# A change to a kernel

A Trainium2 kernel in Tile. Each change is traced through the code before it is run; then its result is given, and at the end why.

## The inputs

From the reference program:

~~~python
D_MODEL = 2048
BATCH = 1
SEQ = 512
DEPTH = 1
HEAD_DIM = 128
FOX_HEADS = 8
RET_HEADS = 8
FOX_WIDTH = FOX_HEADS * HEAD_DIM
RET_WIDTH = RET_HEADS * HEAD_DIM
N_BRANCH = 2
Q_BLOCK = 128
RET_CHUNK = 128
N_GROUPS = 4
EXPERTS_PER_GROUP = 8
N_EXPERTS = N_GROUPS * EXPERTS_PER_GROUP
TOP_K = 2
D_EXPERT = 512
EXPERT_BLOCK = 128
ROPE_BASE = 10000.0
EPS = 1e-6
IN_WIDTH = 3 * FOX_WIDTH + FOX_HEADS + 4 * RET_WIDTH + N_BRANCH * D_MODEL
kernel_name = 'fox_retnet_hier_moe_block'
_drawn_inputs = setup_inputs
def setup_inputs(seed: int = 0) -> dict:
    key = jax.random.key(seed)
    ks = jax.random.split(key, 20)
    f32 = jnp.float32
    nrm = lambda k, shape, scale: jax.random.normal(k, shape, f32) * scale
    x = jax.random.normal(ks[0], (BATCH, SEQ, D_MODEL), f32)
    offsets = jax.random.randint(ks[1], (BATCH, 1), 0, 1024, dtype=jnp.int32)
    positions = offsets + jnp.arange(SEQ, dtype=jnp.int32)[None, :]
    return {
        'x': x,
        'positions': positions,
        'norm_mix_w': 1.0 + nrm(ks[2], (DEPTH, D_MODEL), 0.02),
        'w_in': nrm(ks[3], (DEPTH, D_MODEL, IN_WIDTH), D_MODEL ** -0.5),
        'fox_b_f': 2.0 + nrm(ks[4], (DEPTH, FOX_HEADS), 0.1),
        'ret_gn_w': 1.0 + nrm(ks[5], (DEPTH, RET_WIDTH), 0.02),
        'w_branch': nrm(ks[6], (DEPTH, N_BRANCH, FOX_WIDTH, D_MODEL), FOX_WIDTH ** -0.5),
        'b_gate': nrm(ks[7], (DEPTH, N_BRANCH, D_MODEL), 0.01),
        'w_out': nrm(ks[8], (DEPTH, D_MODEL, D_MODEL), D_MODEL ** -0.5),
        'norm_ffn_w': 1.0 + nrm(ks[9], (DEPTH, D_MODEL), 0.02),
        'w_router_group': nrm(ks[10], (DEPTH, D_MODEL, N_GROUPS), D_MODEL ** -0.5),
        'b_router_group': nrm(ks[11], (DEPTH, N_GROUPS), 0.01),
        'w_router_expert': nrm(ks[12], (DEPTH, D_MODEL, N_EXPERTS), D_MODEL ** -0.5),
        'b_router_expert': nrm(ks[13], (DEPTH, N_EXPERTS), 0.01),
        'w1': nrm(ks[14], (DEPTH, N_EXPERTS, D_MODEL, D_EXPERT), D_MODEL ** -0.5),
        'w3': nrm(ks[15], (DEPTH, N_EXPERTS, D_MODEL, D_EXPERT), D_MODEL ** -0.5),
        'w2': nrm(ks[16], (DEPTH, N_EXPERTS, D_EXPERT, D_MODEL), D_EXPERT ** -0.5),
        'norm_final_w': 1.0 + nrm(ks[17], (D_MODEL,), 0.02),
    }
def setup_inputs(seed=0):
    import zlib
    import numpy as np
    out = dict(_drawn_inputs(seed))
    spreads = {}
    factors = {'ret_gn_w': 4.189,
     'b_gate': 8.0,
     'b_router_group': 22.255,
     'b_router_expert': 4.861,
     'norm_final_w': 7.997,
     'fox_b_f': 3.283,
     'norm_ffn_w': 3.441}
    for name, (base, spread) in spreads.items():
        noise = np.random.default_rng([zlib.crc32(name.encode()), seed]).standard_normal(out[name].shape)
        drawn = base * np.exp(spread * noise) if base else spread * noise
        out[name] = jnp.asarray(drawn.astype(out[name].dtype))
    for name, factor in factors.items():
        out[name] = (out[name] * factor).astype(out[name].dtype)
    return out
~~~

## The kernel

This version passes the check below. Parts that the changes do not touch are left out, as marked.

~~~python
import itertools
import math
from contextlib import ExitStack
import concourse.bass as bass
import concourse.tile as tile
from concourse import mybir
from concourse.bass import ds, IndirectOffsetOnAxis
from concourse.masks import make_identity
from concourse._compat import with_exitstack
F32 = mybir.dt.float32
F32R = mybir.dt.float32r
BF = mybir.dt.bfloat16
I32 = mybir.dt.int32
AF = mybir.ActivationFunctionType
OP = mybir.AluOpType
AX = mybir.AxisListType
PSUM = bass.MemoryType.PSUM
DRAM = bass.MemoryType.DRAM
P = 128
D = 2048
T = 512
NT = T // P
KT = D // P
H = 8
NG = 4
EPG = 8
NE = 32
DE = 512
SLOTS = 64
MAXBLK = 15
EPS = 1e-6
NEG = -1e30
ROPE_BASE = 10000.0
def units_a():
    u = []
    for q in range(2):
        u += [("fv", q, g) for g in range(4)]
# ... lines 38 to 49 left out
class Stream:
    def __init__(self, tc, raw, split):
        self.tc, self.nc, self.raw, self.split = tc, tc.nc, raw, split
        self.src, self.cur, self.half = None, None, 2
    def first(self, src):
        self.cur, self.half = self.raw.tile([P, 2, 2048], F32, name="wraw"), 0
        self.src = src
    def unit(self, src_of=None, after=None, whole=False):
        nc = self.nc
        if self.half == 2:
            self.cur, self.half = self.raw.tile([P, 2, 2048], F32, name="wraw"), 0
            nc.sync.dma_start(self.cur, src_of())
        w = self.cur[:, self.half, :]
        if whole:
            self.half += 1
            return w, None
        hl = self.split.tile([P, 2, 2048], F32R, name="whl")
        hi, lo = hl[:, 0], hl[:, 1]
        n = 2048
        if after is not None:
            with self.tc.issue_after(after[0]), self.tc.issue_after(after[1]):
                nc.scalar.copy(hi, w)
                nc.vector.tensor_sub(lo, w, hi.bitcast(F32))
            self.half += 1
            return hi, lo
        if self.src is not None:
            n = 512 if self.half == 0 else 2048
        for q in range(2048 // n):
            c = slice(q * n, (q + 1) * n)
            if self.src is not None:
                nc.sync.dma_start(w[:, c], self.src[:, self.half, c])
                if n < 2048:
                    self.fill(q)
            nc.scalar.copy(hi[:, c], w[:, c])
            nc.vector.tensor_sub(lo[:, c], w[:, c], hi[:, c].bitcast(F32))
        self.half += 1
        if self.half == 2:
            self.src = None
        return hi, lo
def bcast_rows(src, off, n):
    return bass.AP(tensor=src.tensor, offset=src.offset + off, ap=[[0, P], [1, n]])
def rsqrt(nc, pool, v, n):
    t = pool.tile([P, n], F32, name="rs_t")
    w = pool.tile([P, n], F32, name="rs_w")
# ... lines 94 to 96 left out
    for _ in range(3):
        if n == 1:
            nc.vector.scalar_tensor_tensor(t, w, v, w, op0=OP.mult, op1=OP.mult)
        else:
            nc.vector.tensor_mul(t, w, w)
            nc.vector.tensor_mul(t, t, v)
# ... lines 103 to 106 left out
def hybrid_block(ctx, tc, a, out):
    nc = tc.nc
    order = units_a()
    pool = lambda name, bufs=1, **k: tc.tile_pool(name=name, bufs=bufs, **k)
    hold = lambda name, bufs=1, **k: ctx.enter_context(pool(name, bufs, **k))
    def b3(ap, *shape):
        return ap.to_broadcast([P] + list(shape))
    ctx.enter_context(tc.manual_schedule(engines={mybir.EngineType.SP}))
    consts = hold("consts")
    small = hold("small", 3)
    dram = hold("dram", 1, space=DRAM)
    raw = hold("raw", 2)
    split = hold("split", 2)
    stream = Stream(tc, raw, split)
    pos = [0]
    def unit(kind, i, g=0, after=None):
        assert order[pos[0]] == (kind, i, g), (order[pos[0]], kind, i, g)
        k = pos[0]
        pos[0] += 1
        if k == 0:
            stream.first(a["wA"][0].rearrange("p (u n) -> p u n", u=2))
        return stream.unit(lambda: a["wA"][k // 2].rearrange("p (u n) -> p u n", u=2), after)
    nmw = consts.tile([P, KT], F32, name="nmw")
    nc.sync.dma_start(nmw, a["norm_mix_w"])
    ident = consts.tile([P, P], F32, name="ident")
    make_identity(nc, ident)
    nfw = consts.tile([P, KT], F32, name="nfw")
    nc.gpsimd.dma_start(nfw, a["norm_ffn_w"])
    NR = NG + NE
    gates_d = [[dram.tile([P, T], F32, name=f"gate{n}_{j}") for j in range(KT)] for n in range(2)]
    c_d = dram.tile([H, T], F32, name="c_d")
    ybuf = dram.tile([2 * T, D], F32, name="ybuf")
    scL = ExitStack()
    xin = scL.enter_context(pool("xload", 3, side="right"))
    scO = ExitStack()
    vp = scO.enter_context(pool("v", 8, reuse_waits="tile"))
    scX = ExitStack()
    xp = scX.enter_context(pool("xn", 1))
    xh = xp.tile([P, KT, T], F32R, name="xh")
    xl = xp.tile([P, KT, T], F32R, name="xl")
# ... lines 147 to 150 left out
    scT = ExitStack()
    ca = scT.enter_context(pool("ca", 1, reuse_waits="tile"))
    at = scT.enter_context(pool("at", 2, reuse_waits="tile"))
    def work(name, shape=(P, T), dtype=F32):
        return at.tile(list(shape), dtype, name=name, tag="work", bufs=6)
    rcol = ca.tile([P, NT], F32, name="rcol")
    rrow = ca.tile([P, T], F32, name="rrow")
    xts = {}
    def load_x(g, part=None):
        if g not in xts:
            xts[g] = xin.tile([P, 4, T], F32, name="xt")
        xt = xts[g]
        parts = range(4) if part is None else (part,)
        nc.sync.dma_start(xt[:, parts[0]:parts[-1] + 1], a["xT"][:, 4 * g + parts[0]:4 * g + parts[-1] + 1])
        for kk in parts:
            k = 4 * g + kk
            nc.scalar.activation(xh[:, k], xt[:, kk], AF.Copy, scale=nmw[:, k:k + 1])
            nc.vector.scalar_tensor_tensor(xl[:, k], xt[:, kk], nmw[:, k:k + 1], xh[:, k].bitcast(F32),
                                           op0=OP.mult, op1=OP.subtract)
    stream.fill = lambda q: load_x(0, q)
    def inv_rms():
        ss = small.tile([P, NT], F32, name="ss4")
        for t in range(NT):
            xt = xin.tile([P, D], F32, name="xt")
            nc.sync.dma_start(xt, a["x"][t * P:(t + 1) * P])
            nc.scalar.activation(xt, xt, AF.Square, accum_out=ss[:, t:t + 1])
        nc.vector.tensor_scalar(ss, ss, 1.0 / D, EPS, op0=OP.mult, op1=OP.add)
        nc.vector.tensor_copy(rcol, rsqrt(nc, small, ss, NT))
        rr = psT.tile([P, NT, P], F32, name="pt")
        for t in range(NT):
            nc.tensor.matmul(rr[:, t], rcol[:, t:t + 1].to_broadcast([P, P]), ident, start=True, stop=True)
        nc.scalar.copy(rrow, rr.rearrange("p a b -> p (a b)"))
    def proj_T(kind, i):
        hi, lo = unit(kind, i)
        acc = pj.tile([P, T], F32, name="acc")
        for k in range(KT):
            wh, wl = hi[:, k * P:(k + 1) * P], lo[:, k * P:(k + 1) * P]
            nc.tensor.matmul(acc, wh, xh[:, k], start=(k == 0), stop=False)
            nc.tensor.matmul(acc, wh, xl[:, k], start=False, stop=False)
            nc.tensor.matmul(acc, wl, xh[:, k], start=False, stop=(k == KT - 1))
        return acc
    def proj_V(kind, q):
        v = [vp.tile([P, T], F32, name="v") for _ in range(NT)]
        accs = [pj.tile([P, T], F32, name="acc") for _ in range(NT)]
# ... lines 195 to 212 left out
    cq = ca.tile([P, NT, H], F32, name="cq")
    def decay():
        wf = xin.tile([P, KT, H], F32, name="wf", bufs=1)
        nc.gpsimd.dma_start(wf, a["w_f"])
        wfs = xin.tile([P, KT, 40], F32R, name="wfs", bufs=1)
# ... lines 218 to 222 left out
        acc = pj.tile([P, T], F32, name="acc")
# ... lines 224 to 226 left out
        bf = ca.tile([H, 1], F32, name="bf")
# ... lines 228 to 243 left out
        pt = psT.tile([P, 4, P], F32, name="pt")
# ... lines 245 to 247 left out
    zero = at.tile([P, P], F32, name="zero", bufs=1)
    nc.gpsimd.memset(zero, 0.0)
    def fox_head(h, v):
        acc = proj_T("fq", h)
        qT = at.tile([P, T], F32, name="qT")
        nc.vector.scalar_tensor_tensor(qT, acc, 1.0 / math.sqrt(P), rrow, op0=OP.mult, op1=OP.mult)
        acc = proj_T("fk", h)
        kT = at.tile([P, T], F32, name="kT")
        nc.vector.tensor_mul(kT, acc, rrow)
        ck = at.tile([P, T], F32, name="ck", bufs=1)
        nc.gpsimd.dma_start(ck, bcast_rows(c_d, h * T, T))
        po = psT.tile([P, 4, P], F32, name="pt")
        hs = slice((h % 4) * P, (h % 4 + 1) * P)
        for t in range(NT):
            n = (t + 1) * P
            ts_ = slice(t * P, n)
            S = psS.tile([P, T], F32, name="S")
# ... lines 265 to 270 left out
            mx = small.tile([P, 1], F32, name="mx")
            nc.vector.reduce_max(mx, s[:, :n], axis=AX.X)
            nm = small.tile([P, 1], F32, name="nm")
            nc.vector.tensor_scalar_mul(nm, mx, -1.0)
            sm = small.tile([P, 1], F32, name="sm")
            nc.scalar.activation(s[:, :n], s[:, :n], AF.Exp, bias=nm, accum_out=sm)
            rs = small.tile([P, 1], F32, name="rs")
            nc.vector.reciprocal(rs, sm)
            nc.vector.tensor_scalar_mul(s[:, :n], s[:, :n], rs)
            pp = psS.tile([P, T], F32, name="S")
# ... lines 281 to 291 left out
    def rope_tables():
        cst = ca.tile([P, 2], F32, name="cst")
# ... lines 294 to 297 left out
        kk = work("kk")
        cos = ca.tile([P, T], F32, name="cos")
        sin = ca.tile([P, T], F32, name="sin")
# ... lines 301 to 303 left out
        nc.vector.tensor_scalar(kk, kk, 12582912.0, None, op0=OP.subtract)
# ... lines 305 to 316 left out
    def rotate(acc, cos, sin, name):
        sw = work("sw")
        nc.scalar.copy(sw[0:64], acc[64:128])
        nc.scalar.copy(sw[64:128], acc[0:64])
        r = at.tile([P, T], F32, name=name)
        nc.vector.tensor_mul(r, acc, cos)
        nc.gpsimd.tensor_mul(sw, sw, sin)
        nc.vector.tensor_add(r, r, sw)
        return r
    def ret_head(h, v, cos, sin, gnw):
        qr = rotate(proj_T("rq", h), cos, sin, "qT")
        kr = rotate(proj_T("rk", h), cos, sin, "kT")
        acc = proj_T("rg", h)
# ... lines 330 to 334 left out
        dec = at.tile([P, T], F32, name="ck", bufs=1)
        nc.gpsimd.dma_start(dec, a["decay"][h])
        W = []
        for j in range(NT):
            n = T - j * P
            S = psS.tile([P, T], F32, name="S")
# ... lines 341 to 344 left out
        po = psT.tile([P, 4, P], F32, name="pt")
# ... lines 346 to 350 left out
        st = small.tile([P, NT, 6], F32, name="st")
        mv = small.tile([P, NT, 2], F32, name="mv")
# ... lines 353 to 355 left out
        ve = small.tile([P, NT], F32, name="ve")
        nc.vector.tensor_scalar(ve, mv[:, :, 1], EPS, None, op0=OP.add)
        r = rsqrt(nc, small, ve, NT)
        on = work("on", (P, NT, P))
# ... lines 360 to 362 left out
        pp = psS.tile([P, T], F32, name="S")
# ... lines 364 to 368 left out
    scA = ExitStack()
    o_pool = scA.enter_context(pool("oT", 1, side="right", reuse_waits="tile"))
    oT = [o_pool.tile([P, T], F32, name=f"oT{i}") for i in range(2 * H)]
    for q in range(2):
# ... lines 373 to 377 left out
    gnw = ca.tile([P, H], F32, name="gnw")
# ... lines 379 to 383 left out
    bg = ca.tile([P, 2, KT], F32, name="bg")
# ... lines 385 to 393 left out
    def split_o(pl, tag, i):
        oh.append(pl.tile([P, T], F32R, name=f"oh{i}", tag=tag))
        ol.append(pl.tile([P, T], F32R, name=f"ol{i}", tag=tag))
        hi = nc.scalar.copy(oh[i], oT[i])
        lo = nc.vector.tensor_sub(ol[i], oT[i], oh[i].bitcast(F32))
        return lo.ins, hi.ins
# ... lines 400 to 402 left out
    scX.close()
    os_pool = scO.enter_context(pool("os", 2 * (2 * H - NT), reuse_waits="tile"))
    done = []
    for i in range(NT, 2 * H):
        done.append(split_o(os_pool, "os", i))
    scA.close()
    scM = ExitStack()
    mp = scM.enter_context(pool("mT", 1, side="right", reuse_waits="tile"))
    mh = [mp.tile([P, T], F32R, name=f"mh{j}") for j in range(KT)]
    ml = [mp.tile([P, T], F32R, name=f"ml{j}") for j in range(KT)]
    with pool("mtmp", 2, reuse_waits="tile") as mt:
        for j in range(KT):
            hi, lo = unit("br", j, after=done[3] if j == 1 else None)
            gs, bs = [], []
            for n in range(2):
                g = mt.tile([P, T], F32, name=f"g{n}")
                nc.gpsimd.dma_start(g, gates_d[n][j])
                gs.append(g)
                b = pj.tile([P, T], F32, name="acc")
# ... lines 422 to 433 left out
    scO.close()
    hp = hold("h3", 1, reuse_waits="tile")
    h3 = [hp.tile([P, NT, D], BF, name=f"h3_{i}") for i in range(3)]
    rp = [hold("route", 1, reuse_waits="tile")]
    ones = rp[0].tile([P, P], BF, name="ones")
    nc.gpsimd.memset(ones, 1.0)
    upper = rp[0].tile([P, P], BF, name="upper")
    nc.gpsimd.affine_select(upper, ones, pattern=[[1, P]], compare_op=OP.is_gt, fill=0.0, base=0,
                            channel_multiplier=-1)
    slot1 = rp[0].tile([P, 2, SLOTS], F32, name="slot1")
    nc.gpsimd.iota(slot1, pattern=[[0, 2], [1, SLOTS]], base=1, channel_multiplier=0,
                   allow_small_or_imprecise_dtypes=True)
    rev = rp[0].tile([P, EPG], F32, name="rev")
    nc.gpsimd.iota(rev, pattern=[[-1, EPG]], base=EPG, channel_multiplier=0,
                   allow_small_or_imprecise_dtypes=True)
    br = rp[0].tile([P, NR], F32, name="br")
    nc.gpsimd.dma_start(br, bcast_rows(a["b_router"], 0, NR))
    tok2 = rp[0].tile([P, NT], F32, name="tok2")
    nc.gpsimd.iota(tok2, pattern=[[2 * P, NT]], base=0, channel_multiplier=0,
                   allow_small_or_imprecise_dtypes=True)
    par2 = rp[0].tile([P, NT], F32, name="par2")
    nc.gpsimd.iota(par2, pattern=[[0, NT]], base=0, channel_multiplier=2,
                   allow_small_or_imprecise_dtypes=True)
    aux = rp[0].tile([P, NT, 40], BF, name="aux")
    nc.gpsimd.memset(aux[:, :, 5:8], -4096.0)
    nc.gpsimd.tensor_copy(aux[:, :, 3], tok2)
    nc.gpsimd.tensor_copy(aux[:, :, 4], par2)
    ssh = rp[0].tile([P, NT, 4], F32, name="ssh")
    sum100 = rp[0].tile([P, NR], F32, name="sum100")
    nc.vector.tensor_add(sum100, ident[:, :NR], ident[:, 64:64 + NR])
    def f(name, *shape):
        return rp[0].tile([P] + list(shape), F32, name=name)
    with pool("wr", 1, reuse_waits="tile") as wrp, pool("ht", 2, reuse_waits="tile") as ht:
        wr = wrp.tile([P, KT, NR], F32, name="wr")
        nc.gpsimd.dma_start(wr, a["w_router"])
        nc.vector.tensor_mul(wr, wr, b3(nfw[:, :, None], KT, NR))
        wrs = wrp.tile([P, KT, 100], F32R, name="wrs")
        zr = ht.tile([P, KT, 28], F32, name="zr", tag="l1", bufs=1)
# ... lines 472 to 475 left out
        lg = [psT.tile([P, 2 * P], F32, name=f"lg{p}", tag="pt") for p in range(2)]
        lgs = ht.tile([P, T], F32, name="l1", bufs=1)
        for c in range(4):
            cs = slice(c * T, (c + 1) * T)
            accs = [pj.tile([P, T], F32, name="acc") for _ in range(NT)]
            hc = ht.tile([P, NT, T], F32, name="hc", bufs=1)
            nc.gpsimd.dma_start(hc, a["x"].rearrange("(t p) d -> p t d", p=P)[:, :, cs])
            def residual(t):
                nc.vector.tensor_add(hc[:, t], accs[t], hc[:, t])
            def squares(t):
                sq = ht.tile([P, T], BF, name="sq", bufs=1)
                nc.scalar.activation(sq, hc[:, t], AF.Square, accum_out=ssh[:, t, c:c + 1])
            def turned(blocks):
                pt = psS.tile([P, T], F32, name="S")
                for n, (k, t) in enumerate(blocks):
                    nc.tensor.transpose(pt[:, n * P:(n + 1) * P], hc[:, t, k * P:(k + 1) * P], ident)
                hh = ht.tile([P, T], F32R, name="hh")
                hl = ht.tile([P, T], F32R, name="hl")
                nc.scalar.copy(hh, pt)
                nc.vector.tensor_sub(hl, pt, hh.bitcast(F32))
                return hh, hl
            def logits(d, p, hh, hl):
                nc.tensor.matmul(lg[p][:100], wrs[:, d], hh, start=(d == 0), stop=False)
                nc.tensor.matmul(lg[p][:100], wrs[:, d], hl, start=False, stop=(d == KT - 1))
            def halves(a, i):
                return (x[:, 2 * i * P:(2 * i + 2) * P] for x in a)
            def pair_logits(p, parts):
                for n, hhl in enumerate(parts):
                    for i in range(2):
                        logits(4 * c + 2 * n + i, p, *halves(hhl, i))
                i = nc.scalar.copy(lgs[:100, 2 * p * P:(2 * p + 2) * P], lg[p][:100])
                for t in (2 * p, 2 * p + 1):
                    nc.tensor.matmul(pv[:, t], lgs[:100, t * P:(t + 1) * P], sum100[:100], start=True, stop=True)
                return i
            def pair(p):
                return [turned([(k, t) for k in (2 * n, 2 * n + 1) for t in (2 * p, 2 * p + 1)])
                        for n in range(2)]
            def split_h(t):
                nc.scalar.copy(h3[0][:, t, cs], hc[:, t])
                nc.gpsimd.tensor_sub(hc[:, t], hc[:, t], h3[0][:, t, cs])
                nc.scalar.copy(h3[1][:, t, cs], hc[:, t])
                nc.gpsimd.tensor_sub(h3[2][:, t, cs], hc[:, t], h3[1][:, t, cs])
            last = c == 3
            for g in range(4):
                hi, lo = unit("wo", c, g)
                for t in range(NT):
                    if last and g == 3 and t == 3:
                        residual(0), residual(1)
                        p01 = pair(0)
                    for kk in range(4):
                        k = 4 * g + kk
                        s = slice(t * P, (t + 1) * P)
                        wh, wl = hi[:, kk * T:(kk + 1) * T], lo[:, kk * T:(kk + 1) * T]
                        nc.tensor.matmul(accs[t], mh[k][:, s], wh, start=(k == 0), stop=False)
                        nc.tensor.matmul(accs[t], mh[k][:, s], wl, start=False, stop=False)
                        nc.tensor.matmul(accs[t], ml[k][:, s], wh, start=False, stop=(k == KT - 1))
            if last:
                residual(2), residual(3)
                p23 = pair(1)
                pv = psS.tile([P, NT, NR], F32, name="pv", tag="S")
                pair_logits(0, p01)
                logits_out = pair_logits(1, p23)
                for t in range(NT):
                    squares(t)
            else:
                for t in range(NT):
                    residual(t)
# ... lines 543 to 551 left out
        nc.vector.tensor_scalar(vh, vh, 1.0 / D, EPS, op0=OP.mult, op1=OP.add)
        rh = rsqrt(nc, rp[0], vh, NT)
        nc.vector.tensor_mul(L, pv, b3(rh[:, :, None], NT, NR))
        nc.vector.tensor_add(L, L, b3(br[:, None, :], NT, NR))
    scM.close()
    scP.close()
    scC = ExitStack()
    rp[0] = scC.enter_context(pool("route2", 1, reuse_waits="tile"))
    idb = rp[0].tile([P, P], BF, name="idb")
    nc.gpsimd.tensor_copy(idb, ident)
    fold = rp[0].tile([P, P], F32, name="fold")
    half = P // 2
    nc.vector.tensor_add(fold[:, :half], ident[:, :half], ident[:, half:])
    nc.vector.tensor_add(fold[:, half:], ident[:, :half], ident[:, half:])
    iota32 = rp[0].tile([P, NE], F32, name="iota32")
    nc.gpsimd.iota(iota32, pattern=[[1, NE]], base=0, channel_multiplier=0,
                   allow_small_or_imprecise_dtypes=True)
    def first_max(src, *n):
        def spread(x):
            return x.unsqueeze(len(n)).to_broadcast([P] + list(n))
        x = f"fm{len(tags)}"
        tags.append(x)
# ... lines 574 to 579 left out
        nc.vector.tensor_tensor(s, src, spread(m), op=OP.is_equal)
        nc.vector.tensor_mul(s, s, rv.to_broadcast([P] + list(n)))
        nc.vector.reduce_max(m2, s, axis=AX.X)
        nc.vector.tensor_tensor(oh, s, spread(m2), op=OP.is_equal)
        return m, oh
    tags, scr = [], {}
    LE = L[:, :, NG:].rearrange("p t (g j) -> p t g j", g=NG)
# ... lines 587 to 592 left out
    A = rp[0].tile([P, NT, NE], BF, name="A")
# ... lines 594 to 597 left out
    nc.vector.tensor_add(A, A1.rearrange("p t g j -> p t (g j)"), A2)
    psA = scC.enter_context(pool("psA", 2, space=PSUM))
    psG = scC.enter_context(pool("psG", 2, space=PSUM))
    psR = scC.enter_context(pool("psR", 2, space=PSUM))
    psY = scC.enter_context(pool("psY", 2, space=PSUM))
    rk = psY.tile([P, NT, NE], F32, name="rk", tag="y")
    for t in range(NT):
        for u in range(t):
            nc.tensor.matmul(rk[:, t], ones, A[:, u], start=(u == 0), stop=False)
        nc.tensor.matmul(rk[:, t], upper, A[:, t], start=(t == 0), stop=True)
    rank1 = f("rank1", NT, NE)
    nc.vector.scalar_tensor_tensor(rank1, rk, 1.0, A, op0=OP.add, op1=OP.mult)
    def split3(dst, src):
        r = f("s3", NT)
        nc.vector.tensor_copy(dst[:, :, 0], src)
        nc.vector.tensor_sub(r, src, dst[:, :, 0])
        nc.vector.tensor_copy(dst[:, :, 1], r)
        nc.vector.tensor_sub(dst[:, :, 2], r, dst[:, :, 1])
    split3(aux, rh)
    fwk = rp[0].tile([KT, P], F32, name="fwk")
    nc.gpsimd.dma_start(fwk, a["norm_final_w"].rearrange("o (k p) -> (o k) p", p=P))
    auxw = rp[0].tile([P, NT, 3], BF, name="auxw")
    cp = scC.enter_context(pool("cx", 2, reuse_waits="tile"))
    raw2 = scC.enter_context(pool("raw2", 2, reuse_waits="tile"))
    gathering = []
    def prep(rsel, is2, eng, late=False):
        S = cp.tile([P, NT, P], BF, name="S")
        for t in range(NT):
            i = eng.tensor_scalar(S[:, t], slot1.rearrange("p a b -> p (a b)"), rsel[:, t:t + 1], None,
                                  op0=OP.is_equal)
        gathering.append(i.ins)
        ax = psY.tile([P, 40], F32, name="ax", tag="y")
        for t in range(NT):
            nc.tensor.matmul(ax, S[:, t], aux[:, t], start=(t == 0), stop=(t == NT - 1))
        rs = cp.tile([P, 1], F32, name="rs", bufs=3)
        nc.vector.reduce_sum(rs, ax[:, 0:3], axis=AX.X)
        xs = cp.tile([P, KT, SLOTS], F32, name="xs")
        for g in range(2):
            ks = slice(8 * g, 8 * g + 8)
            gp = psG.tile([P, 8, SLOTS], F32, name="gp")
            for d in range(8):
                for t in range(NT):
                    for i in range(3):
                        nc.tensor.matmul(gp[:, d], h3[i][:, t, (8 * g + d) * P:(8 * g + d + 1) * P],
                                         S[:, t, :SLOTS], start=(t == 0 and i == 0),
                                         stop=(t == NT - 1 and i == 2))
            nc.vector.tensor_mul(xs[:, ks], gp, b3(nfw[:, ks, None], 8, SLOTS))
        if late:
            ws = psY.tile([P, 3], F32, name="ws", tag="y")
            for t in range(NT):
                nc.tensor.matmul(ws, S[:, t], auxw[:, t], start=(t == 0), stop=(t == NT - 1))
            wsl = cp.tile([P, 1], F32, name="wsl", bufs=1)
            nc.vector.reduce_sum(wsl, ws, axis=AX.X)
            sp = psR.tile([P, NT, P], F32, name="tr")
            for t in range(NT):
                nc.tensor.matmul(sp[:, t], S[:, t], idb, start=True, stop=True)
            sT = cp.tile([P, NT, P], F32R, name="sT", bufs=1)
            nc.scalar.copy(sT, sp)
            return xs, rs, (wsl, sT)
        ix = cp.tile([P, 1], F32, name="ix", bufs=3)
        idx = cp.tile([P, 1], I32, name="idx", bufs=3)
        nc.vector.reduce_sum(ix, ax[:, 3:6], axis=AX.X)
        nc.vector.scalar_tensor_tensor(idx, ix, 4096.0, is2(ax[:, 8:40]), op0=OP.add, op1=OP.add)
        return xs, rs, idx
    def halves_mm(acc, st, w, first, last):
        for m in range(2):
            nc.tensor.matmul(acc[m * SLOTS:(m + 1) * SLOTS], st, w[m], start=first, stop=last)
    def gemm1(blk, pieces):
        xs, rs, idx = blk
        acc = psA.tile([P, DE], F32, name="ab")
        for g in range(4):
            w = next(pieces)
            for kk in range(4):
                k = 4 * g + kk
                halves_mm(acc, xs[:, k], [w[:, m, kk * DE:(kk + 1) * DE] for m in range(2)],
                          k == 0, k == KT - 1)
        sb = cp.tile([P, DE], F32, name="ab", bufs=1)
        nc.scalar.activation(sb, acc, AF.Copy, scale=rs)
        tr = psR.tile([P, 4, P], F32, name="tr")
        for k in range(4):
            nc.tensor.transpose(tr[:, k], sb[:, k * P:(k + 1) * P], ident)
        sg = cp.tile([P, 4, SLOTS], F32, name="sg", bufs=1)
        nc.scalar.activation(sg, tr[:, :, :SLOTS], AF.Silu)
        gs = cp.tile([P, 4, SLOTS], F32, name="gs")
        last_ins.append(nc.vector.tensor_mul(gs, tr[:, :, SLOTS:], sg))
        return gs, idx
    last_ins = []
    yp = []
    def gemm2(blk, pieces, late=False):
        gs, idx = blk
        if late:
            wsl, sT = idx
            ys = yp[0].tile([P, D], F32R, name="ys")
        else:
            ysb = yp[0].tile([SLOTS, D], F32, name="ysb")
        for q in range(2):
            w = next(pieces)
            y = psY.tile([P, DE], F32, name="y")
            for k in range(4):
                halves_mm(y, gs[:, k], [w[:, m, k * DE:(k + 1) * DE] for m in range(2)], k == 0, k == 3)
            for m in range(2):
                ym = y[m * SLOTS:(m + 1) * SLOTS]
                cs = slice((2 * q + m) * DE, (2 * q + m + 1) * DE)
                if late:
                    yt = cp.tile([SLOTS, DE], F32, name="yt")
                    nc.scalar.activation(yt, ym, AF.Copy, scale=wsl[m * SLOTS:(m + 1) * SLOTS])
                    nc.scalar.copy(ys[:SLOTS, cs], yt)
                    nc.vector.tensor_sub(ys[SLOTS:, cs], yt, ys[:SLOTS, cs].bitcast(F32))
                elif m:
                    nc.vector.tensor_copy(ysb[:, cs], ym)
                else:
                    nc.scalar.copy(ysb[:, cs], ym)
        if late:
            return sT, ys
        nc.gpsimd.indirect_dma_start(
            out=ybuf, out_offset=IndirectOffsetOnAxis(ap=idx[:SLOTS, :1], axis=0),
            in_=ysb, in_offset=None, bounds_check=2 * T - 1, oob_is_err=False)
    loads = iter(itertools.cycle([raw, raw, split, split, raw2, raw2]))
    def piece_tile(pl):
        return pl.tile([P, 2, 2048], F32, name="wraw", tag="whl" if pl is split else "wraw")
    def w13(we, g):
        return we.rearrange("(m q) p (u n) -> m q u p n", m=3, u=2)[:2, g // 2, g % 2].rearrange("m p n -> p m n")
    def w2(we, q):
        return we[4 + q].rearrange("p (u n) -> p u n", u=2)
    def pieces_of(e, part):
        for i in range(2 if part else 4):
            w = piece_tile(next(loads))
            nc.sync.dma_start(w, (w2 if part else w13)(a["wM"][e], i))
            yield w
    def prep_e(e):
        return prep(rank1[:, :, e], lambda c: c[:, e:e + 1], nc.gpsimd if e else nc.vector, e == NE - 1)
    def extra_blocks():
        cnt = psY.tile([P, NE], F32, name="cnt", tag="y")
        for t in range(NT):
            nc.tensor.matmul(cnt, ones, A[:, t], start=(t == 0), stop=(t == NT - 1))
        nb, gt, en = f("nb", NE), f("gt", NE), f("en", NE)
        nc.vector.tensor_scalar(nb, cnt, float(SLOTS), None, op0=OP.is_gt)
        for i in range(2, T // SLOTS):
            nc.vector.tensor_scalar(gt, cnt, float(i * SLOTS), None, op0=OP.is_gt)
            nc.vector.tensor_add(nb, nb, gt)
        nc.vector.memset(gt, 1.0)
        nc.vector.tensor_tensor_scan(en, gt, nb, 0.0, op0=OP.mult, op1=OP.add)
        sta, it = f("sta", NE), f("it", 1)
        nc.vector.tensor_sub(sta, en, nb)
        nc.vector.memset(it, 0.0)
        nblk = rp[0].tile([P, 1], I32, name="nblk")
        nc.vector.tensor_copy(nblk, en[:, NE - 1:NE])
        eid = rp[0].tile([P, 1], I32, name="eid")
        return nblk, eid, sta, en, it
    def spread_fw():
        fw = yp[0].tile([P, D], F32, name="fw")
        for g in range(4):
            b = psR.tile([P, 4, P], F32, name="tr")
            for k in range(4):
                j = 4 * g + k
                nc.tensor.matmul(b[:, k], ident[:KT, j:j + 1].to_broadcast([KT, P]), fwk, start=True, stop=True)
            nc.scalar.copy(fw[:, g * T:(g + 1) * T], b.rearrange("p a b -> p (a b)"))
        return fw
    def mixing():
        def softmax_parts(src, m, n, name):
            s, z = f(name + "x", NT, n), f(name + "z", NT)
            nc.vector.tensor_sub(s, src, b3(m[:, :, None], NT, n))
            nc.scalar.activation(s, s, AF.Exp)
            nc.vector.reduce_sum(z, s, axis=AX.X)
            nc.vector.reciprocal(z, z)
            return s, z
        _, pg = softmax_parts(L[:, :, :NG], gm, NG, "pg")
        sel, es, m1 = LE2, f("es", NT, EPG), f("m1", NT)
        nc.vector.tensor_mul(sel, LE, ohg_b)
        nc.vector.reduce_sum(es, sel.rearrange("p t g j -> p t j g"), axis=AX.X)
        nc.vector.reduce_max(m1, es, axis=AX.X)
        pe, pz = softmax_parts(es, m1, EPG, "pe")
        nc.vector.tensor_mul(pe, pe, b3(pz[:, :, None], NT, EPG))
        wt, wsum = f("wt", 2, NT), f("wsum", NT)
        for n, one in enumerate((A1, A2.rearrange("p t (g j) -> p t g j", g=NG))):
            nc.vector.tensor_mul(sel, one, b3(pe[:, :, None, :], NT, NG, EPG))
            nc.vector.reduce_sum(wt[:, n], sel, axis=AX.XY)
        nc.vector.tensor_add(wsum, wt[:, 0], wt[:, 1])
        nc.vector.reciprocal(wsum, wsum)
        nc.vector.tensor_mul(wsum, wsum, pg)
        for n in range(2):
            nc.vector.tensor_mul(wt[:, n], wt[:, n], wsum)
        wl, w2 = f("wl", NT), f("wl2", NT)
        nc.vector.tensor_mul(wl, wt[:, 0], A1.rearrange("p t g j -> p t (g j)")[:, :, NE - 1])
        nc.vector.tensor_mul(w2, wt[:, 1], A2[:, :, NE - 1])
        nc.vector.tensor_add(wl, wl, w2)
        split3(auxw, wl)
        return wt
    yp.append(scC.enter_context(pool("yout", 1, reuse_waits="tile")))
    x0 = prep_e(0)
    prev = None
    for e in range(NE):
        if e == NE - 1:
            gemm2(prev, pieces_of(e - 1, 1))
            fw = spread_fw()
        cur = gemm1(x0, pieces_of(e, 0))
        if e == 8:
            with tc.issue_after(last_ins[-1].ins):
                nblk, eid, sta, en, it = extra_blocks()
        if e == 12:
            with tc.issue_after(last_ins[-1].ins):
                wtf = mixing()
        if e + 1 < NE:
            x0 = prep_e(e + 1)
        if 0 < e < NE - 1:
            gemm2(prev, pieces_of(e - 1, 1))
        prev = cur
    def diagonals():
        dgs = cp.tile([P, NT, P], F32, name="dgs", tag="ab", bufs=1)
        for t in range(NT):
            nc.gpsimd.tensor_scalar_mul(dgs[:, t], ident, wtf[:, 1, t:t + 1])
        return dgs
    dgs = diagonals()
    sT, ys = gemm2(prev, pieces_of(NE - 1, 1), True)
    yv = ybuf.rearrange("(t p k) d -> t p k d", p=P, k=2)
    def combine(dgs, first=False):
        def load_y(t):
            yb = piece_tile(next(loads) if first else raw)
            nc.sync.dma_start(yb, yv[t])
            return [[yb[:, k, c * T:(c + 1) * T] for c in range(4)] for k in range(2)]
        ybs = [load_y(t) for t in range(NT)] if first else None
        for t in range(NT):
            y0, y1 = ybs[t] if first else load_y(t)
            r = raw2.tile([P, D], F32, name="res", tag="wraw")
            dg = dgs[:, t]
            ss = small.tile([P, 4], F32, name="ss4")
            for c in (2, 3, 0, 1):
                cs = slice(c * T, (c + 1) * T)
                pr = psY.tile([P, T], F32, name="y") if c % 2 else psA.tile([P, T], F32, name="ab")
                for i in range(3):
                    nc.tensor.matmul(pr, idb, h3[i][:, t, cs], start=(i == 0), stop=False)
                if c:
                    nc.tensor.matmul(pr, dg, y1[c], start=False, stop=False)
                nc.tensor.matmul(pr, sT[:, t], ys[:, cs], start=False, stop=True)
                nc.vector.scalar_tensor_tensor(r[:, cs], y0[c], wtf[:, 0, t:t + 1], pr,
                                               op0=OP.mult, op1=OP.add)
                if not c:
                    nc.vector.scalar_tensor_tensor(r[:, cs], y1[c], wtf[:, 1, t:t + 1], r[:, cs],
                                                   op0=OP.mult, op1=OP.add)
                nc.scalar.activation(pr, r[:, cs], AF.Square, accum_out=ss[:, c:c + 1])
                if c > 1:
                    nc.gpsimd.tensor_mul(r[:, cs], r[:, cs], fw[:, cs])
            v = small.tile([P, 1], F32, name="v1")
            nc.vector.reduce_sum(v, ss, axis=AX.X)
            nc.vector.tensor_scalar(v, v, 1.0 / D, EPS, op0=OP.mult, op1=OP.add)
            w = rsqrt(nc, small, v, 1)
            for c in (2, 0, 3, 1):
                cs = slice(c * T, (c + 1) * T)
                if c < 2:
                    nc.vector.scalar_tensor_tensor(r[:, cs], r[:, cs], w, fw[:, cs], op0=OP.mult, op1=OP.mult)
                else:
                    nc.scalar.activation(r[:, cs], r[:, cs], AF.Copy, scale=w)
            for c in (2, 0):
                cs = slice(c * T, (c + 2) * T)
                nc.sync.dma_start(out[t * P:(t + 1) * P, cs], r[:, cs])
    combine(dgs, True)
    n_extra = nc.values_load(nblk[0:1, 0:1], min_val=0, max_val=MAXBLK)
    with tc.If(n_extra > 0):
        with tc.For_i(0, n_extra, 1):
            ind, tmp, e1, base = f("ind", NE), f("tmp", NE), f("e1", 1), f("base", 1)
            nc.vector.tensor_scalar(ind, sta, it, None, op0=OP.is_le)
            nc.vector.tensor_scalar(tmp, en, it, None, op0=OP.is_gt)
# ... lines 860 to 865 left out
            nc.vector.tensor_sub(base, it, base)
            nc.vector.tensor_scalar(base, base, 1.0, float(SLOTS), op0=OP.add, op1=OP.mult)
            rsel, tmp4 = f("rsel", NT), f("tmp4", NT, NE)
            nc.vector.tensor_mul(tmp4, rank1, b3(ind[:, None, :], NT, NE))
            nc.vector.reduce_sum(rsel, tmp4, axis=AX.X)
            nc.vector.tensor_scalar(rsel, rsel, base, None, op0=OP.subtract)
            nc.vector.tensor_scalar_add(it, it, 1.0)
            def is2(c):
                nc.vector.tensor_mul(tmp, c, ind)
                r = cp.tile([P, 1], F32, name="is2")
                nc.vector.reduce_sum(r, tmp, axis=AX.X)
                return r
            ev = nc.values_load(eid[0:1, 0:1], engines=[mybir.EngineType.SP], min_val=0, max_val=NE - 1)
            def pieces_dyn(part):
                we = a["wM"][ds(ev, 1)].rearrange("e q p n -> (e q) p n")
                for i in range(2 if part else 4):
                    w = piece_tile(raw2)
                    nc.sync.dma_start(w, (w2 if part else w13)(we, i))
                    yield w
            gemm2(gemm1(prep(rsel, is2, nc.vector), pieces_dyn(0)), pieces_dyn(1))
        combine(diagonals())
    scC.close()
def layout(i):
    import numpy as np
    c = np.ascontiguousarray
    w = {k: np.asarray(v) for k, v in i.items()}
    win = w["w_in"][0].reshape(KT, P, -1)
    off = {"fq": 0, "fk": 1024, "fv": 2048, "rq": 3080, "rk": 4104, "rv": 5128, "rg": 6152,
           "g0": 7176, "g1": 7176 + 2048}
    wb = w["w_branch"][0].reshape(2 * H, P, D)
    wo = w["w_out"][0].reshape(KT, P, D)
    order = units_a()
    wa = np.empty((len(order) // 2, P, 2, 2048), np.float32)
    for n, (kind, j, g) in enumerate(order):
        if kind in ("fv", "rv"):
            s = win[4 * g:4 * g + 4, :, off[kind] + 512 * j:off[kind] + 512 * (j + 1)]
        elif kind == "br":
            s = wb[:, :, 128 * j:128 * (j + 1)]
        elif kind == "wo":
            s = wo[4 * g:4 * g + 4, :, 512 * j:512 * (j + 1)]
        else:
            s = win[:, :, off[kind] + 128 * j:off[kind] + 128 * (j + 1)]
        wa[n // 2, :, n % 2] = s.transpose(1, 0, 2).reshape(P, 2048)
    wm = np.empty((NE, 6, P, 2, 2048), np.float32)
    for n, k in enumerate(("w1", "w3")):
        s = w[k][0].reshape(NE, 2, 2, 4, P, DE)
        wm[:, 2 * n:2 * n + 2] = s.transpose(0, 1, 4, 2, 3, 5).reshape(NE, 2, P, 2, 2048)
    s = w["w2"][0].reshape(NE, 4, P, 2, 2, 512)
    wm[:, 4:6] = s.transpose(0, 3, 2, 4, 1, 5).reshape(NE, 2, P, 2, 2048)
    half = P // 2
    inv = ROPE_BASE ** (-np.arange(half) / half)
    rope = np.stack([np.tile(inv, 2), np.repeat([-1.0, 1.0], half)], 1).astype(np.float32)
    lg = np.log1p(-(2.0 ** (-5.0 - np.arange(H))))
    df = np.arange(T)[None, :] - np.arange(P)[:, None]
    dec = np.where(df >= 0, np.exp(np.maximum(df, 0) * lg[:, None, None]) / math.sqrt(P), 0.0)
    return {
        "x": c(w["x"][0]), "positions": c(w["positions"]), "norm_mix_w": c(w["norm_mix_w"].reshape(KT, P).T),
        "xT": c(w["x"][0].T.reshape(KT, P, T).transpose(1, 0, 2)),
        "wA": wa.reshape(-1, P, 4096), "wM": wm.reshape(NE, 6, P, 4096),
        "w_f": c(win[:, :, 3072:3080].transpose(1, 0, 2)), "fox_b_f": c(w["fox_b_f"].reshape(H, 1)),
        "ret_gn_w": c(w["ret_gn_w"].reshape(H, P).T),
        "b_gate": c(w["b_gate"].reshape(2, KT, P).transpose(2, 0, 1)),
        "norm_ffn_w": c(w["norm_ffn_w"].reshape(KT, P).T),
        "w_router": c(np.concatenate([w["w_router_group"][0], w["w_router_expert"][0]], 1)
                      .reshape(KT, P, NG + NE).transpose(1, 0, 2)),
        "b_router": c(np.concatenate([w["b_router_group"], w["b_router_expert"]], 1)),
        "norm_final_w": c(w["norm_final_w"].reshape(1, D)),
        "rope": rope, "decay": c(dec.astype(np.float32)),
    }
def kernel(**inputs):
# ... lines 936 to 938 left out
    from concourse.bass_utils import run_bass_kernel_spmd as _run
    nc = _bacc.Bacc("TRN2", target_bir_lowering=False, num_devices=1)
    arrays, args = {}, {}
    for name, v in layout(inputs).items():
        arrays[f"in_{name}_dram"] = v
        args[name] = nc.dram_tensor(f"in_{name}_dram", v.shape, _mybir.dt.from_np(v.dtype),
                                    kind="ExternalInput").ap()
    out = nc.dram_tensor("out_0_dram", (T, D), F32, kind="ExternalOutput").ap()
    with _tile.TileContext(nc, schedule_with_timeline_sim=True) as tc:
        hybrid_block(tc, args, out)
    r = _run(nc, [arrays], core_ids=[0])
    return r.results[0]["out_0_dram"].reshape(1, T, D)
~~~

## The check

Each version is built for the chip and then run in the instruction-level simulator with its race detector on. The run must end, and the outputs must be finite and agree with the reference within bounds. A version can fail by a data race, a semaphore race, a deadlock, NaN or inf, wrong values, a read of memory that it has not written, or a refusal by the build. The simulator fills memory that was never written with NaN and refuses most reads of bytes that still belong to an earlier tile. Tile gives a tile its slot at its first write; tiles of one tag take their slots in the order in which the code first writes them, while other ready work may be reordered; a deadlock over slots is found when the kernel is built. The race detector takes semaphore waits and drains, with what follows from them, as order. Queue order serves between TensorE's matmuls and transposes, except in the row-tile case below; on another engine it does not order a compute instruction's write after an earlier compute instruction's read, whatever the distance. It also counts as data races, when nothing orders them, two engines on one PSUM bank and 32-partition quadrant, reads included; two matmuls from different row tiles of one tiling mode into one bank and quadrant; and two Pool instructions in which different Q7 cores both read or both write the same 16 partitions, the cores being counted from each operand's start partition. A wait on an engine's compute instruction covers its earlier compute instructions. Most reads of SBUF or PSUM bytes last written under another tensor's name are refused, padding included.

## Change 1, to the kernel above

~~~diff
--- before.py
+++ after.py
@@ -28,6 +28,7 @@
 DE = 512
 SLOTS = 64
 MAXBLK = 15
+NR2 = 3
 EPS = 1e-6
 NEG = -1e30
 ROPE_BASE = 10000.0
@@ -559,10 +560,6 @@
     rp[0] = scC.enter_context(pool("route2", 1, reuse_waits="tile"))
     idb = rp[0].tile([P, P], BF, name="idb")
     nc.gpsimd.tensor_copy(idb, ident)
-    fold = rp[0].tile([P, P], F32, name="fold")
-    half = P // 2
-    nc.vector.tensor_add(fold[:, :half], ident[:, :half], ident[:, half:])
-    nc.vector.tensor_add(fold[:, half:], ident[:, :half], ident[:, half:])
     iota32 = rp[0].tile([P, NE], F32, name="iota32")
     nc.gpsimd.iota(iota32, pattern=[[1, NE]], base=0, channel_multiplier=0,
                    allow_small_or_imprecise_dtypes=True)
@@ -618,7 +615,12 @@
     nc.gpsimd.dma_start(fwk, a["norm_final_w"].rearrange("o (k p) -> (o k) p", p=P))
     auxw = rp[0].tile([P, NT, 3], BF, name="auxw")
     cp = scC.enter_context(pool("cx", 2, reuse_waits="tile"))
-    raw2 = scC.enter_context(pool("raw2", 2, reuse_waits="tile"))
+    raw2 = scC.enter_context(pool("raw2", 1, reuse_waits="tile"))
+    slots = [(raw, "wraw")] * 2 + [(raw2, f"r{i}") for i in range(NR2)] + [(split, "whl")] * 2
+    loads = itertools.cycle(slots)
+    def buffer(shape=(P, 4096)):
+        pl, tag = next(loads)
+        return pl.tile(list(shape), F32, name="wraw", tag=tag)
     gathering = []
     def prep(rsel, is2, eng, late=False):
         S = cp.tile([P, NT, P], BF, name="S")
@@ -665,11 +667,11 @@
     def gemm1(blk, pieces):
         xs, rs, idx = blk
         acc = psA.tile([P, DE], F32, name="ab")
-        for g in range(4):
-            w = next(pieces)
-            for kk in range(4):
-                k = 4 * g + kk
-                halves_mm(acc, xs[:, k], [w[:, m, kk * DE:(kk + 1) * DE] for m in range(2)],
+        for g in range(2):
+            w = [next(pieces), next(pieces)]
+            for kk in range(8):
+                k = 8 * g + kk
+                halves_mm(acc, xs[:, k], [w[m][:, kk * DE:(kk + 1) * DE] for m in range(2)],
                           k == 0, k == KT - 1)
         sb = cp.tile([P, DE], F32, name="ab", bufs=1)
         nc.scalar.activation(sb, acc, AF.Copy, scale=rs)
@@ -683,23 +685,24 @@
         return gs, idx
     last_ins = []
     yp = []
-    def gemm2(blk, pieces, late=False):
+    def gemm2(blk, pieces, late=False, ysb=None):
         gs, idx = blk
         if late:
             wsl, sT = idx
-            ys = yp[0].tile([P, D], F32R, name="ys")
-        else:
+            ys = yp[0].tile([P, D], F32R, name="ys", tag="ysb")
+        elif ysb is None:
             ysb = yp[0].tile([SLOTS, D], F32, name="ysb")
         for q in range(2):
             w = next(pieces)
             y = psY.tile([P, DE], F32, name="y")
             for k in range(4):
-                halves_mm(y, gs[:, k], [w[:, m, k * DE:(k + 1) * DE] for m in range(2)], k == 0, k == 3)
+                halves_mm(y, gs[:, k], [w[:, (4 * m + k) * DE:(4 * m + k + 1) * DE] for m in range(2)],
+                          k == 0, k == 3)
             for m in range(2):
                 ym = y[m * SLOTS:(m + 1) * SLOTS]
                 cs = slice((2 * q + m) * DE, (2 * q + m + 1) * DE)
                 if late:
-                    yt = cp.tile([SLOTS, DE], F32, name="yt")
+                    yt = cp.tile([SLOTS, DE], F32, name="yt", tag="xs")
                     nc.scalar.activation(yt, ym, AF.Copy, scale=wsl[m * SLOTS:(m + 1) * SLOTS])
                     nc.scalar.copy(ys[:SLOTS, cs], yt)
                     nc.vector.tensor_sub(ys[SLOTS:, cs], yt, ys[:SLOTS, cs].bitcast(F32))
@@ -712,17 +715,10 @@
         nc.gpsimd.indirect_dma_start(
             out=ybuf, out_offset=IndirectOffsetOnAxis(ap=idx[:SLOTS, :1], axis=0),
             in_=ysb, in_offset=None, bounds_check=2 * T - 1, oob_is_err=False)
-    loads = iter(itertools.cycle([raw, raw, split, split, raw2, raw2]))
-    def piece_tile(pl):
-        return pl.tile([P, 2, 2048], F32, name="wraw", tag="whl" if pl is split else "wraw")
-    def w13(we, g):
-        return we.rearrange("(m q) p (u n) -> m q u p n", m=3, u=2)[:2, g // 2, g % 2].rearrange("m p n -> p m n")
-    def w2(we, q):
-        return we[4 + q].rearrange("p (u n) -> p u n", u=2)
-    def pieces_of(e, part):
-        for i in range(2 if part else 4):
-            w = piece_tile(next(loads))
-            nc.sync.dma_start(w, (w2 if part else w13)(a["wM"][e], i))
+    def pieces_of(we, part):
+        for q in ((4, 5) if part else (0, 2, 1, 3)):
+            w = buffer()
+            nc.sync.dma_start(w, we[q])
             yield w
     def prep_e(e):
         return prep(rank1[:, :, e], lambda c: c[:, e:e + 1], nc.gpsimd if e else nc.vector, e == NE - 1)
@@ -744,15 +740,13 @@
         nc.vector.tensor_copy(nblk, en[:, NE - 1:NE])
         eid = rp[0].tile([P, 1], I32, name="eid")
         return nblk, eid, sta, en, it
-    def spread_fw():
-        fw = yp[0].tile([P, D], F32, name="fw")
+    def spread_fw(fw):
         for g in range(4):
             b = psR.tile([P, 4, P], F32, name="tr")
             for k in range(4):
                 j = 4 * g + k
                 nc.tensor.matmul(b[:, k], ident[:KT, j:j + 1].to_broadcast([KT, P]), fwk, start=True, stop=True)
             nc.scalar.copy(fw[:, g * T:(g + 1) * T], b.rearrange("p a b -> p (a b)"))
-        return fw
     def mixing():
         def softmax_parts(src, m, n, name):
             s, z = f(name + "x", NT, n), f(name + "z", NT)
@@ -788,9 +782,10 @@
     prev = None
     for e in range(NE):
         if e == NE - 1:
-            gemm2(prev, pieces_of(e - 1, 1))
-            fw = spread_fw()
-        cur = gemm1(x0, pieces_of(e, 0))
+            fw = yp[0].tile([P, D], F32, name="fw")
+            gemm2(prev, pieces_of(a["wM"][e - 1], 1))
+            spread_fw(fw)
+        cur = gemm1(x0, pieces_of(a["wM"][e], 0))
         if e == 8:
             with tc.issue_after(last_ins[-1].ins):
                 nblk, eid, sta, en, it = extra_blocks()
@@ -800,7 +795,7 @@
         if e + 1 < NE:
             x0 = prep_e(e + 1)
         if 0 < e < NE - 1:
-            gemm2(prev, pieces_of(e - 1, 1))
+            gemm2(prev, pieces_of(a["wM"][e - 1], 1))
         prev = cur
     def diagonals():
         dgs = cp.tile([P, NT, P], F32, name="dgs", tag="ab", bufs=1)
@@ -808,17 +803,16 @@
             nc.gpsimd.tensor_scalar_mul(dgs[:, t], ident, wtf[:, 1, t:t + 1])
         return dgs
     dgs = diagonals()
-    sT, ys = gemm2(prev, pieces_of(NE - 1, 1), True)
+    sT, ys = gemm2(prev, pieces_of(a["wM"][NE - 1], 1), True)
     yv = ybuf.rearrange("(t p k) d -> t p k d", p=P, k=2)
     def combine(dgs, first=False):
         def load_y(t):
-            yb = piece_tile(next(loads) if first else raw)
+            yb = buffer((P, 2, D))
             nc.sync.dma_start(yb, yv[t])
-            return [[yb[:, k, c * T:(c + 1) * T] for c in range(4)] for k in range(2)]
+            return yb[:, 0], yb[:, 1]
         ybs = [load_y(t) for t in range(NT)] if first else None
         for t in range(NT):
-            y0, y1 = ybs[t] if first else load_y(t)
-            r = raw2.tile([P, D], F32, name="res", tag="wraw")
+            r, y1 = ybs[t] if first else load_y(t)
             dg = dgs[:, t]
             ss = small.tile([P, 4], F32, name="ss4")
             for c in (2, 3, 0, 1):
@@ -827,12 +821,12 @@
                 for i in range(3):
                     nc.tensor.matmul(pr, idb, h3[i][:, t, cs], start=(i == 0), stop=False)
                 if c:
-                    nc.tensor.matmul(pr, dg, y1[c], start=False, stop=False)
+                    nc.tensor.matmul(pr, dg, y1[:, cs], start=False, stop=False)
                 nc.tensor.matmul(pr, sT[:, t], ys[:, cs], start=False, stop=True)
-                nc.vector.scalar_tensor_tensor(r[:, cs], y0[c], wtf[:, 0, t:t + 1], pr,
+                nc.vector.scalar_tensor_tensor(r[:, cs], r[:, cs], wtf[:, 0, t:t + 1], pr,
                                                op0=OP.mult, op1=OP.add)
                 if not c:
-                    nc.vector.scalar_tensor_tensor(r[:, cs], y1[c], wtf[:, 1, t:t + 1], r[:, cs],
+                    nc.vector.scalar_tensor_tensor(r[:, cs], y1[:, cs], wtf[:, 1, t:t + 1], r[:, cs],
                                                    op0=OP.mult, op1=OP.add)
                 nc.scalar.activation(pr, r[:, cs], AF.Square, accum_out=ss[:, c:c + 1])
                 if c > 1:
@@ -876,13 +870,8 @@
                 nc.vector.reduce_sum(r, tmp, axis=AX.X)
                 return r
             ev = nc.values_load(eid[0:1, 0:1], engines=[mybir.EngineType.SP], min_val=0, max_val=NE - 1)
-            def pieces_dyn(part):
-                we = a["wM"][ds(ev, 1)].rearrange("e q p n -> (e q) p n")
-                for i in range(2 if part else 4):
-                    w = piece_tile(raw2)
-                    nc.sync.dma_start(w, (w2 if part else w13)(we, i))
-                    yield w
-            gemm2(gemm1(prep(rsel, is2, nc.vector), pieces_dyn(0)), pieces_dyn(1))
+            we = a["wM"][ds(ev, 1)].rearrange("e q p n -> (e q) p n")
+            gemm2(gemm1(prep(rsel, is2, nc.vector), pieces_of(we, 0)), pieces_of(we, 1), False, buffer((SLOTS, D)))
         combine(diagonals())
     scC.close()
 def layout(i):
~~~

### Trace

1. The diff, in order.
- `NR2 = 3` is a new constant.
- `fold` and the local `half` go, with two VectorE adds.
- `raw2` becomes one slot per tag, with tags r0, r1, r2. `slots`, `loads` and `buffer` make a cycle of seven tiles: raw twice, r0, r1, r2, split twice.
- gemm1 takes pairs of [P, 4096] pieces and indexes `w[m]` by 8 k-steps.
- gemm2 indexes `(4 * m + k) * DE` and takes an optional `ysb`. `ys` shares tag "ysb", and `yt` shares tag "xs" in cx.
- `pieces_of` takes a weight view and loads rows 0, 2, 1, 3, then 4, 5.
- `spread_fw` fills a tile made before gemm2 of expert 30.
- combine loads y through `buffer` and accumulates in place in the k = 0 half. The "res" tile goes.
- The dynamic loop uses `pieces_of(we, ...)` and `buffer((SLOTS, D))` for its result.

2. Does anything printed read `fold` or the outer `half`? `fold` appears only in its own adds, and `layout` defines its own `half`. Part of first_max and lines 587 to 592 and 594 to 597 are left out, so those cannot be checked. The neighbours `idb` (Pool) and `iota32` (Pool) have their own dependencies, and no wait was carried by the two adds alone.

3. Is the w1/w3 indexing right? `layout` reshapes w1 to (NE, 2, 2, 4, P, DE) and transposes it to (NE, half, P, 2, 4, DE). Within a row of half g, columns are (u*4+kk)*512 for k = 8g + 4u + kk. The new code reads `w[m][:, kk * DE:(kk + 1) * DE]` with kk 0..7 and k = 8g + kk.
Rows 0 and 1 are w1, and 2 and 3 are w3. The order (0, 2, 1, 3) gives g=0: w1 half 0 and w3 half 0; g=1: rows 1 and 3. At g=1, kk=7: k=15, columns 3584:4096, stop true. m=0 stays w1 and m=1 stays w3, so SiLU on `tr[:, :, :SLOTS]` still sees w1.

4. Is w2 right? The transpose (0, 3, 2, 4, 1, 5) gives (NE, q, P, m, k, 512), so the column is (4m+k)*512. The code reads exactly that; m=1, k=3 ends at 4096. Output columns `(2 * q + m) * DE` are unchanged, as are both partition halves of the PSUM tile and its flags.

5. Can the slot ring deadlock? SP follows code order because of `manual_schedule`. Expert e, for e from 1 to 30, calls six buffers: four for gemm1(e), then two for gemm2(e-1). Load n reuses the slot of load n-7.
First trips: loads 0..3 take raw, raw, r0, r1 (expert 0). Expert 1's loads 4..7 take r2, split, split, raw. Load 7 waits for load 0's matmuls, already ahead of it.
A middle load 100 waits for load 93, whose readers need only loads issued earlier. gemm1 holds two tiles at once, well within seven. Last: 32*6 = 192 loads, 192 mod 7 = 3, so the y loads 192..195 take r1, r2, split, split. Their previous holders are loads 185, 186 and then the two preceding split pieces, all consumed by gemms traced before. No load waits on a later SP instruction.

6. y loads: who wrote the bytes? Each DMA fills the whole [P, 2, D] tile from `yv[t]` before any read. Rows of `ybuf` for expert 31 or for overflow have no printed initial write, and their initialisation, if any, is in the left-out part. The same rows are loaded as before, and the change alters neither the scatter indices nor the set of rows read.

7. Does in-place `r` lose data? c runs 2, 3, 0, 1. Each c reads `r[:, cs]` once as y0 and writes it back over the same columns, with `pr` the sole PSUM tensor input. At c=0 the second op adds `y1[:, cs]`, in the other half of the tile, untouched by `r`. For c>1 Pool multiplies by `fw` after the Square read, an overlap Tile tracks. The out DMAs read `r`, and the slot is released only after them. Input and output patterns coincide exactly, so no partial overlap arises.

8. Can `ys` in tag "ysb" (one slot) block? Code order of first writes is ysb of experts 0..30, then `ys`. gemm2(30) runs at e = 31, and its scatter reads only ysb and idx, so the slot frees. `ys` then lives until the second combine.
Would the dynamic gemm2 ask for that slot? It receives `buffer((SLOTS, D))`, so `elif ysb is None` is false and no "ysb" tile is made. That closes the possible cycle.

9. Ring inside the loop. Argument order: gemm1 consumes four, then `pieces_of(we, 1)` is only created, then `buffer((SLOTS, D))`, then two in gemm2. After 196 loads, 196 mod 7 = 0: raw, raw, r0, r1; result in r2; w2 in split, split. All seven differ, so the result never shares with w2. Four copies write all 64 rows by 2048 columns before the scatter reads them. The next iteration's reuse is ordered by Tile's back-edge. The second combine starts at 203 mod 7 = 0: raw, raw, r0, r1, one load per t, each released by earlier work.

10. `yt` in tag "xs": [64, 512] is 2 KiB in a 4 KiB slot, two slots. xs of expert 31 ends in gemm1(31), traced before late gemm2. Four `yt` tiles alternate, each written by ScalarE before the copy and the subtract read it. The subtract's two SBUF inputs both start at partition 0. Nothing reads beyond what was written.

11. `fw` is first written in `spread_fw` and has its own tag; `combine` sees it in the enclosing scope. `we[q]` is [P, 4096], matching the tile, and the dynamic view is indexed statically after the rearrange.

12. Space. Growth: raw2 +16 KiB; less ys 8, yt 2*2 = 4 and fold 0.5: +3.5 KiB. Large parts: raw 32, split 32, raw2 48, h3 48, yout 16, cx about 17 (xs 8, S 2, ab 2, sg 1, gs 2, sT 2), making 193 KiB. Route pools, consts and small look like 8 to 10 KiB. That is about 203 against the 208 KiB that the Trainium skill's SBUF page gives as usable. A byte total cannot be formed, since first_max's scratch and others are left out; the estimate fits with a narrow margin.

13. Weighing. Indexing, ring order, tag sharing and in-place accumulation all close. The riskiest new access is the loop's result tile in the weight ring, closed by the argument order that gives it r2 and by `elif ysb is None`. The residual risk is SBUF space. The forecast is that the version passes.

Verdict before the run: it passes the check (chance of passing: 83 in 100).

### Result

The version passed the check. It also gave the right result on a Trainium2 chip.

## Why change 1 passed

A near version deadlocked:

~~~text
DeadlockException: Deadlock detected!
Tile ysb_19286 (needed by I-18976, BassTileLoopBlock from kernel.py::850) is waiting for a slot of tag 'ysb' (without tag= or offset=, a tile's tag is its name) of pool 'yout' (bufs=1); all of that tag's slots are held by ys_18686.
If the tiles on a line above must be live at the same time, raise bufs= for their tag or give some of them another tag.
  line 936, in kernel: with _tile.TileContext(nc, schedule_with_timeline_sim=True) as tc:
~~~

From that version to this one:

~~~diff
--- before.py
+++ after.py
@@ -686,10 +686,10 @@
     last_ins = []
     yp = []
-    def gemm2(blk, pieces, late=False):
+    def gemm2(blk, pieces, late=False, ysb=None):
         gs, idx = blk
         if late:
             wsl, sT = idx
             ys = yp[0].tile([P, D], F32R, name="ys", tag="ysb")
-        else:
+        elif ysb is None:
             ysb = yp[0].tile([SLOTS, D], F32, name="ysb")
         for q in range(2):
@@ -872,5 +872,5 @@
             ev = nc.values_load(eid[0:1, 0:1], engines=[mybir.EngineType.SP], min_val=0, max_val=NE - 1)
             we = a["wM"][ds(ev, 1)].rearrange("e q p n -> (e q) p n")
-            gemm2(gemm1(prep(rsel, is2, nc.vector), pieces_of(we, 0)), pieces_of(we, 1))
+            gemm2(gemm1(prep(rsel, is2, nc.vector), pieces_of(we, 0)), pieces_of(we, 1), False, buffer((SLOTS, D)))
         combine(diagonals())
     scC.close()
~~~

The new sharing is the place most easily broken: `ys` now takes `tag="ysb"` in `yout`, which has one slot. `ys` is read by both `combine` calls, and the second runs after the dynamic loop, so its slot cannot be released before the loop.

In the near version the loop's `gemm2` reached the `else:` branch and created another `ysb` tile. The build reported `ysb_19286`, needed by a `BassTileLoopBlock`, waiting for the slot of tag `ysb` held by `ys_18686`, with `bufs=1`. The loop waits for the slot, while the last readers of `ys` come after the loop.

This version passes `buffer((SLOTS, D))`, and `elif ysb is None:` skips the allocation. The result tile comes from the weight ring instead. Each iteration takes seven buffers: four for `gemm1`, then the result, then two for `gemm2`. The ring has seven slots, and 192 weight loads plus four y loads make 196, a multiple of seven, so the result falls on `r2` and the last two weights on `split`.

The rule on slots comes from the message and the checker's terms; the lifetime of `ys` comes from the code.

The trace in hindsight. Step 8 decided it: it asked whether the dynamic `gemm2` would claim the slot held by `ys`, and closed that with `elif ysb is None`. Step 9 closed the replacement's own slot use; its counts 196, 7 and 203 hold. Step 2 rests partly on left-out lines of first_max, step 6 on an unprinted initial write of `ybuf`, and step 12 on an estimate with unseen tiles. The accepted build settles the space doubt and any unseen use of `fold`; the pass settles the `ybuf` doubt for the tested inputs.

To carry over. When a tile that lives across a dynamic loop is moved onto a one-slot tag, check whether the loop body allocates that tag. If the body borrows a ring slot instead, count the ring position and the buffers live at once through one iteration.
